# A change to a kernel

A Trainium2 kernel in raw Bass. Each change is traced through the code before it is run; then its result is given, and at the end why.

## The inputs

From the reference program:

~~~python
D_MODEL = 1024
BATCH = 1
SEQ = 128
DEPTH = 2
DEC_BATCH = 1
DEC_SEQ = 256
PAST_LEN = 128
GRID_W = 64
A_HEADS = 4
A_DH = 64
A_DV = 128
B_HEADS = 8
B_DH = 64
NA_ROWS = 8
NA_COLS = 16
C_HEADS = 4
C_DK = 64
C_DV = 128
RET_CHUNK = 128
N_BRANCH = 3
N_EXPERTS = 16
EXPERT_FF = 1024
EC_FACTOR = 2
ROPE_BASE = 10000.0
EPS = 1e-6
Q_BLOCK = 128
NEG_INF = -1e30
A_QK = A_HEADS * 2 * A_DH
A_V = A_HEADS * A_DV
B_W = B_HEADS * B_DH
C_QK = C_HEADS * C_DK
C_V = C_HEADS * C_DV
D_IN = 2 * A_QK + A_V + 3 * B_W + 2 * C_QK + 2 * C_V + N_BRANCH * D_MODEL
kernel_name = 'hybrid_diffusion_trunk_step'
~~~

The reference program's inputs, by name, type and shape:

~~~text
x_prompt: float32 [1, 128, 1024]
x_sample: float32 [1, 256, 1024]
cache_a_k: float32 [1, 2, 128, 4, 2, 64]
cache_a_v: float32 [1, 2, 128, 4, 128]
cache_b_k: float32 [1, 2, 128, 8, 64]
cache_b_v: float32 [1, 2, 128, 8, 64]
state_c_fwd: float32 [1, 2, 4, 64, 128]
state_c_bwd: float32 [1, 2, 4, 64, 128]
c: float32 [1, 1024]
c_ctx: float32 [1024]
w_mod: float32 [2, 1024, 6144]
b_mod: float32 [2, 6144]
norm_mix: float32 [2, 1024]
norm_ffn: float32 [2, 1024]
w_in: float32 [2, 1024, 7680]
diff_lambda: float32 [2, 4, 64]
diff_norm: float32 [2, 512]
na_rpb: float32 [2, 8, 15, 31]
ret_decay: float32 [2, 2, 4]
ret_norm: float32 [2, 512]
w_proj_a: float32 [2, 512, 1024]
w_proj_b: float32 [2, 512, 1024]
w_proj_c: float32 [2, 512, 1024]
w_out: float32 [2, 1024, 1024]
w_router: float32 [2, 1024, 16]
w_exp_gate: float32 [2, 16, 1024, 1024]
w_exp_up: float32 [2, 16, 1024, 1024]
w_exp_down: float32 [2, 16, 1024, 1024]
norm_final: float32 [1024]
~~~

## The kernel

This version passes the check below. Parts that the changes do not touch are left out, as marked.

~~~python
import math
from contextlib import ExitStack
import numpy as np
import concourse.bass as bass
from concourse import mybir
F32 = mybir.dt.float32
ALU = mybir.AluOpType
ACT = mybir.ActivationFunctionType
AX_X = mybir.AxisListType.X
P = 128
D = 1024
KD = D // P
NBLK = 3
T = NBLK * P
CTX = slice(0, P)
LAT = slice(P, T)
DEPTH = 2
GRID_W = 64
# ... lines 19 to 22 left out
NE = 16
CAP_CTX = 2 * P // NE
CAP_LAT = 2 * (T - P) // NE
HALF = P // 2
QUAD = 4
QUADS = NE // QUAD
SLOTS = 32
ROWS = CAP_LAT + CAP_CTX
EPS = 1e-6
SCALE = 64 ** -0.5
NEG = -1e30
SLAB = 512
RING = 4
EXPERT_SLABS = 6
EXPERT_BUFFERS = 9
# ... lines 38 to 43 stand in the diff
_at = 0
for _name, _width in (("ident", P), ("ones", P), ("eps", 1), ("one", 1), ("slot", SLOTS), ("gather_experts", NE),
                      ("cos", 2 * P), ("sin", 2 * P), ("below", P), ("above", P), ("is_below", P), ("is_above", P),
                      ("since", P), ("until", P), ("k_until", 1), ("k_since", 1), ("window", GRID_W)):
    CONST_AT[_name] = (_at, _at + _width)
# ... lines 49 to 52 left out
SPARE = 3
assert CONST_HEAD % 2 == 0 and CONST_COLS - CONST_HEAD + SCALARS >= 3 * SLAB
# ... lines 55 to 89 left out
    layer = np.zeros((DEPTH, 2), np.float32)
    for l in range(DEPTH):
        lam_init = 0.8 - 0.6 * math.exp(-0.3 * l)
        layer[l] = lam_init, 1.0 - lam_init
    return t, layer
def build(nc, x_in, cvec, cache_kT, cache_v, state_in_dram, w_mod, layer_vectors, layer_scalars,
          w_in, rpb_bias, w_pa, w_pb, w_pc, w_out, w_router, w_gate, w_up, w_down, norm_final, const_in,
          y_out, new_ak, new_av, new_bk, new_bv, new_sf, new_sb):
# ... lines 98 to 100 left out
    with ctx:
        ring = sb("ring", [P, RING, KD, SLAB])
        xT = sb("xT", [P, KD, T])
        hT = sb("hT", [P, KD, T])
# ... lines 105 to 112 left out
        final_gain = sb("final_gain", [P, KD])
        square_mem = sb("square", [P, T + SLAB])
        square = square_mem[:, 0:2 * T].rearrange("p (u t) -> p u t", u=2)
        rs = sb("rs", [P, T])
# ... lines 117 to 156 left out
        v_rows = dense[:, 24 * T:24 * T + 9 * SLAB].rearrange("p (m b e) -> p m b e", m=3, b=NBLK)
        assert 24 * T + 9 * SLAB <= DENSE
        vc_rows = merged.rearrange("p k t -> p (k t)")[:, 0:2 * SLAB]
        av_c = merged.rearrange("p k t -> p (k t)")[:, 0:SLAB]
        bv_c = merged.rearrange("p k t -> p (k t)")[:, SLAB:2 * SLAB]
        bias1 = merged.rearrange("p k t -> p (k t)")[:, 2 * SLAB:6 * SLAB].rearrange("p (h n) -> p h n", h=HEADS_B)
        bias = [bias0, bias1]
        ctx_state = bias0.rearrange("p h n -> p (h n)")[:, 0:SLAB].rearrange("p (d c e) -> p d c e", d=2, c=2)
# ... lines 165 to 174 left out
        x_rows = hT[:].rearrange("p k t -> p (k t)").rearrange("p (b d) -> p b d", b=NBLK)
# ... lines 176 to 187 left out
        xgT = dense[:, 4096:4096 + KD * QUAD * ROWS + 16]
        xgT_by_slot = xgT[:, 0:KD * QUAD * ROWS].rearrange("p (k s) -> p k s", s=ROWS)
        assert 4096 + KD * QUAD * ROWS + 16 == DENSE - 8192
        pick = tmp[:, 0, :].rearrange("p (b e s) -> p b e s", b=NBLK, e=QUAD)
        pick_g = tmp[:, 1, :].rearrange("p (b e s) -> p b e s", b=NBLK, e=QUAD)
        pick_gT = rs[:]
        act = flat(state0)
        hid = flat(state1)
        squared = [square[:, 0, :], square[:, 1, :], tmp[:, 1, :], act[:, 0:T]]
# ... lines 197 to 202 stand in the diff
        slot_of = routing[:, NBLK * NE:2 * NBLK * NE].rearrange("p (b e) -> p b e", b=NBLK)
        best = decay_t[:].rearrange("p a h -> p (a h)")[:, 0:16]
        left = square[:, 0, :]
        chosen = square[:, 1, :]
        place = tmp[:, 0, :]
        psum = ctx.enter_context(nc.psum_tensor("psum", [P, 8, SLAB], F32))
        Z = [0, 1]
        S = [2, 3]
        TR = [4, 7]
# ... lines 212 to 217 stand in the diff
            counts.append((s, per_layer))
            return s
        counts = []
        def from_layer(layer):
            def at(s, n):
                return layer * [k for other, k in counts if other is s][0] + n
            return at
        slab_in = [sem(f"slab_in{i}") for i in range(RING)]
        slab_rest = [sem(f"slab_rest{i}") for i in range(RING)]
# ... lines 227 to 233 stand in the diff
        head_in = sem("head_in")
        const_in_sb = sem("const_in_sb")
        vec_in = sem("vec_in")
        small_in = sem("small_in", 16)
        act_link = sem("act_link")
        dve_link = sem("dve_link")
        pool_link = sem("pool_link")
        c_ready = sem("c_ready")
# ... lines 242 to 247 stand in the diff
        values_in = sem("values_in", 16)
        state_in = sem("state_in", 16)
        bias_in = sem("bias_in", 32)
        stored = sem("stored", 32)
# ... lines 252 to 335 left out
        pick_ready = sem("pick_ready", QUADS)
        pick_g_ready = sem("pick_g_ready", QUADS)
        xg_full = sem("xg_full", 4 * QUADS)
        xg_act = sem("xg_act", 2 * QUADS)
        xg_dve = sem("xg_dve", 2 * QUADS)
        ht_full = sem("ht_full", NE)
        ht_read = sem("ht_read", NE)
        pgT_full = sem("pgT_full", QUADS)
        pgT_read = sem("pgT_read", QUADS)
# ... lines 345 to 348 left out
        down_full = sem("down_full", 2 * NE)
        down_act = sem("down_act", NE + 1)
        down_dve = sem("down_dve", NE + 1)
        sc_full = sem("sc_full", KD * QUADS)
        sc_read = sem("sc_read", KD * QUADS)
        V, A_, G, M = nc.vector, nc.scalar, nc.gpsimd, nc.tensor
# ... lines 355 to 374 left out
        EXPERT_ORDER = ([(0, s) for s in range(4)]
# ... lines 376 to 453 left out
        BUFFERS = [expert_buffers(l) for l in range(DEPTH)]
# ... lines 455 to 458 left out
        IN_PLACES = [x for i, x in enumerate(EXPERT_ORDER) if i != SPARE]
        OF_BUFFER = [len([i for i in range(len(IN_PLACES)) if i % EXPERT_BUFFERS == b]) for b in range(EXPERT_BUFFERS)]
        decay_cols = decays[:].rearrange("p c t -> p (c t)")
        SPARE_BLOCKS = ([kc_cols[:, n * SLAB:(n + 1) * SLAB] for n in range(2)] + [decay_cols[:, n * SLAB:(n + 1) * SLAB] for n in range(2)]
                        + [hid] + [const[:, CONST_HEAD + n * SLAB:CONST_HEAD + (n + 1) * SLAB] for n in range(3)])
        def expert_landed(l, i):
            return 16 * (l * OF_BUFFER[i % EXPERT_BUFFERS] + i // EXPERT_BUFFERS + 1)
        def last_in_buffer(b):
            return max(i for i in range(len(IN_PLACES)) if i % EXPERT_BUFFERS == b)
        LAST_DOWN = ((NE - 1, 4), (NE - 1, 5))
        assert EXPERT_ORDER[-2:] == list(LAST_DOWN)
        def whole_slab(x):
            return x.rearrange("p k n -> p (k n)").rearrange("p (k n) -> p k n", k=KD)
        def expert_used(l, i):
            e, s = IN_PLACES[i]
            signal = (gate_h, up_h, down_full)[s // 2]
            return signal, from_layer(l)(signal, 2 * e + s % 2 + 1)
# ... lines 476 to 495 left out
        with nc.Block() as block:
            @block.sync
            def _(sp):
                def load_half(layer, n, part):
                    to, of = slab_into(layer, n), slab_source(layer, n)
                    half = to.shape[1] // 2
                    rows = slice(half * part, half * (part + 1))
                    sp.dma_start(to[:, rows], of[:, rows]).then_inc((slab_in, slab_rest)[part][n % RING], 16)
# ... lines 504 to 508 left out
                sp.dma_start(xT[:], x_in).then_inc(x_loaded, 16)
# ... lines 510 to 517 left out
                for layer in range(DEPTH):
                    at = from_layer(layer)
                    def load_expert(i):
                        e, s = IN_PLACES[i]
                        w = (w_gate, w_up, w_down)[s // 2]
                        sp.dma_start(BUFFERS[layer][i % EXPERT_BUFFERS], w[layer, e, s % 2]).then_inc(expert_in[i % EXPERT_BUFFERS], 16)
                    def load_spare():
                        e, s = EXPERT_ORDER[SPARE]
                        cols = w_up[layer, e, s % 2].rearrange("p k n -> p (k n)")
                        sp.wait_ge(br_read, at(br_read, 3 * KD))
                        sp.wait_ge(c_done, at(c_done, HEADS_C))
                        sp.wait_ge(stored, at(stored, 32))
                        at_block = 0
                        for to in (kc_cols, decay_cols, hid, const[:, CONST_HEAD:CONST_HEAD + 3 * SLAB]):
# ... lines 532 to 543 stand in the diff
                            sp.wait_ge(c_done, at(c_done, HEADS_C))
                            sp.wait_ge(ko_st, at(ko_st, 32))
                            sp.wait_ge(v_stored, at(v_stored, 32))
                        elif i == 4:
                            sp.wait_ge(br_full, at(br_full, 3 * KD))
                        elif i == 8:
                            sp.wait_ge(w_full, at(w_full, KD))
                            sp.wait_ge(stored, at(stored, 32))
# ... lines 552 to 555 left out
                    for n in range(after_first if layer == 0 else 0, len(SLABS[layer])):
                        if n == (after_first + 1 if layer == 0 else RING):
                            if layer == 0:
                                sp.dma_start(const[:, CONST_HEAD:CONST_COLS], const_in[:, CONST_HEAD:]).then_inc(const_in_sb, 16)
                                sp.dma_start(final_gain[:], norm_final).then_inc(const_in_sb, 16)
                            else:
                                sp.wait_ge(chunk_ready, layer)
                                sp.wait_ge(sc_full, layer * KD * QUADS)
# ... lines 564 to 577 left out
                        else:
                            signal, count = expert_used(layer - 1, last_in_buffer(ring_position(layer - 1, n % RING)))
                            sp.wait_ge(signal, count)
                        load_slab(layer, n)
                    for c, (l, j) in enumerate(CHAIN[layer]):
                        buffer_free(CHAIN_AT[c])
                        sp.dma_start(whole_slab(BUFFERS[layer][CHAIN_AT[c]]), w_mod[l, j]).then_inc(chain_in[c], 16)
# ... lines 585 to 587 left out
                    e, s = IN_PLACES[SPLIT]
                    w = (w_gate, w_up, w_down)[s // 2][layer, e, s % 2]
                    sp.wait_ge(w_full, at(w_full, KD - 2))
                    sp.dma_start(BUFFERS[layer][SPLIT][:, 0:2], w[:, 0:2]).then_inc(split_in, 16)
                    buffer_free(SPLIT)
                    sp.dma_start(BUFFERS[layer][SPLIT][:, 2:4], w[:, 2:4]).then_inc(expert_in[SPLIT], 16)
                    for i in [8, 3, 4, 5] + list(range(EXPERT_BUFFERS, len(IN_PLACES))):
                        if i in CHAIN_AT[0:len(CHAIN[layer])]:
                            l, j = CHAIN[layer][CHAIN_AT.index(i)]
                            sp.wait_ge(z_full, f_of("mod", l, j) + 1)
                        elif i < EXPERT_BUFFERS:
                            buffer_free(i)
# ... lines 600 to 613 stand in the diff
            def _(pool):
                link = chain(pool, pool_link)
                def add_squares(layer, mixer):
                    at = from_layer(layer)
# ... lines 618 to 624 left out
                for layer in range(DEPTH):
# ... lines 626 to 629 left out
                    link(G.tensor_tensor(in_decay[:], in_decay[:], c_("is_below").unsqueeze(1).to_broadcast(four), ALU.mult))
                    link(G.tensor_tensor(bwd_decay[:], bwd_decay[:], c_("is_above").unsqueeze(1).to_broadcast(four), ALU.mult))
                    G.tensor_tensor(in_decay[:], in_decay[:], bwd_decay[:], ALU.add).then_inc(in_decay_ready, 1)
                    pool.wait_ge(bias_in, at(bias_in, 32))
                    for b in bias:
                        rows = b.rearrange("p h (r c) -> p (h r) c", c=GRID_W)
                        G.tensor_tensor(rows, rows, c_("window").unsqueeze(1).to_broadcast([P, 32, GRID_W]), ALU.add).then_inc(bias_ready, 1)
# ... lines 637 to 640 left out
                    G.memset(xgT[:, KD * QUAD * ROWS:KD * QUAD * ROWS + 16], 0.0).then_inc(rows_zero, 1)
                    add_squares(layer, 1)
                    pool.wait_ge(up_h, at(up_h, 2))
                    for rows in out_ctx:
                        G.memset(rows, 0.0).then_inc(ctx_zero, 1)
                    add_squares(layer + 1, 0)
            @block.tensor
            def _(pe):
                def norm_part(bank, mixer, k, of_layer=None):
# ... lines 650 to 652 left out
                    M.matmul(psum[:, bank, 0:T], ones, squared[k % 4], start=k == added and k < KD - 1, stop=k == KD - 1).then_inc(sq_summed, 1)
                def norm_added(bank, mixer, of_layer=None):
# ... lines 655 to 657 left out
                    M.matmul(psum[:, bank, 0:T], ones, sum_sq, start=added == KD - 1, stop=False)
                def norm_sum(bank, mixer, of_layer=None):
                    l = layer if of_layer is None else of_layer
                    for k in range(ADDED[l, mixer], KD - 1):
                        norm_part(bank, mixer, k, of_layer)
                    norm_added(bank, mixer, of_layer)
                    norm_part(bank, mixer, KD - 1, of_layer)
                pe.wait_ge(c_ready, 1)
                pe.wait_ge(head_in, 16)
                for layer in range(DEPTH):
# ... lines 668 to 682 left out
                    def mod_slab(l, j):
# ... lines 684 to 692 left out
                        bank = bank_free(f)
# ... lines 694 to 714 left out
                    def z_group(l, g):
# ... lines 716 to 720 left out
                        bank = bank_free(f)
# ... lines 722 to 733 left out
                    def a_norm(l, t):
                        f = f_of("norm", l, t)
                        pe.wait_ge(a_sq, at(a_sq, t + 1))
                        M.matmul(psum[:, bank_free(f), 0:T], ones, square[:, t % 2, :], start=True, stop=True).then_inc(z_full, 1)
# ... lines 738 to 883 left out
                    def c_mean(h):
# ... lines 885 to 889 left out
                        M.matmul(psum[:, TR[0], 0:T], ones, c_raw[:, h % 2, :], start=True, stop=True).then_inc(cmean_full, 1)
                    def c_var(h):
# ... lines 892 to 894 left out
                        M.matmul(psum[:, TR[1], 0:T], ones, square[:, h % 2, :], start=True, stop=True).then_inc(cvar_full, 1)
# ... lines 896 to 928 left out
                    for j in range(KD):
# ... lines 930 to 943 left out
                        if j == 1:
# ... lines 945 to 947 left out
                            for k in range(KD):
                                q = k % 4
                                last = M.matmul(psum[32 * q:32 * q + 32, O[0], 0:2], w_r[:, k, :], modT_all[:, layer, 24 + k, :], start=k < 4, stop=k >= 4)
# ... lines 951 to 955 left out
                    norm_added(TR[0], 1)
                    pe.wait_ge(shift_ready, at(shift_ready, 3))
                    M.matmul(psum[:, O[1], 0:NBLK * NE], ones, router_shift.rearrange("p g e -> p (g e)"), start=True, stop=False)
                    router_part(range(4, KD - 1))
                    norm_part(TR[0], 1, KD - 1)
                    router_part(range(KD - 1, KD)).then_inc(lgT_full, 1)
                    def x_transposed(n):
                        b, half = divmod(n, 2)
                        for q in range(4):
                            last = transpose(psum[:, X_BANKS[n], q * P:(q + 1) * P], xT[:, 4 * half + q, b * P:(b + 1) * P])
# ... lines 966 to 968 left out
                    for b in range(NBLK):
                        last = M.matmul(psum[:, O[1], b * NE:(b + 1) * NE], tmp[:, 1, b * P:(b + 1) * P], c_("gather_experts"), start=False, stop=b == NBLK - 1)
                    last.then_inc(lg_full, 1)
                    pe.wait_ge(rs_ready, at(rs_ready, 2))
                    for b in range(NBLK):
                        last = M.matmul(psum[:, TR[0], 2 * b:2 * b + 2], rs[:, b * P:(b + 1) * P], ident[:, 0:2], start=True, stop=True)
# ... lines 975 to 978 left out
                    for b in range(NBLK):
                        last = transpose(psum[0:NE, TR[1], b * P:(b + 1) * P], aff[:, b, :])
# ... lines 981 to 989 left out
                    for b in range(NBLK):
                        last = transpose(psum[:, TR[0], b * NE:(b + 1) * NE], place[0:NE, b * P:(b + 1) * P])
# ... lines 992 to 996 left out
                    def gather(quad):
# ... lines 998 to 1002 left out
                        if quad >= 2:
                            pe.wait_ge(sc_read, at(sc_read, KD * (quad - 1)))
                        for half in range(2):
                            chunks = range(4 * half, 4 * half + 4)
                            for k in chunks:
                                for b in (1, 2):
                                    last = M.matmul(psum[:, XG[half], (k % 4) * P:(k % 4 + 1) * P], x_rows[:, b, k * P:(k + 1) * P],
                                                    pick[:, b].rearrange("p e s -> p (e s)"), start=b == 1, stop=b == 2)
                            last.then_inc(xg_full, 1)
                            for k in chunks:
# ... lines 1013 to 1020 stand in the diff
                            else:
                                i = IN_PLACES.index((expert, s))
                                w = BUFFERS[layer][i % EXPERT_BUFFERS]
                                pe.wait_ge(expert_in[i % EXPERT_BUFFERS], expert_landed(layer, i))
                                if i == SPLIT:
                                    pe.wait_ge(split_in, at(split_in, 16))
                            if expert % QUAD == 0 and s < 2:
                                pe.wait_ge(xg_act, at(xg_act, 2 * (expert // QUAD) + s + 1))
                                pe.wait_ge(xg_dve, at(xg_dve, 2 * (expert // QUAD) + s + 1))
                            for kk in range(KD // 2):
                                k = (s % 2) * (KD // 2) + kk
                                for half in range(2):
                                    last = M.matmul(psum[HALF * half:HALF * (half + 1), bank, :], lhsT(k),
                                                    SPARE_BLOCKS[2 * kk + half] if spare else w[:, kk, half * SLAB:(half + 1) * SLAB], start=k == 0, stop=k == KD - 1)
                            last.then_inc(signal, 1)
                    def gathered_chunk(expert):
                        def chunk(k):
                            at = (k * QUAD + expert % QUAD) * ROWS
                            return xgT[:, at:at + HALF]
                        return chunk
                    def gate_product(expert):
                        if expert >= 1:
                            pe.wait_ge(silu_ready, at(silu_ready, expert))
                        product(expert, 0, S[0], gate_h, gathered_chunk(expert))
                    def up_product(expert):
                        if expert >= 1:
                            pe.wait_ge(hid_ready, at(hid_ready, expert))
                        else:
                            pe.wait_ge(z_read, ALL_FILLERS[layer])
                        product(expert, 2, S[1], up_h, gathered_chunk(expert))
                    def hidden_transposed(expert):
                        pe.wait_ge(hid_ready, at(hid_ready, expert + 1))
                        if expert >= 1:
                            pe.wait_ge(ht_read, at(ht_read, expert))
                        for q in range(4):
                            last = transpose(psum[:, TR[0], q * P:(q + 1) * P], hid[:, q * P:(q + 1) * P])
                        last.then_inc(ht_full, 1)
                    def down_product(expert):
                        pe.wait_ge(ht_read, at(ht_read, expert + 1))
# ... lines 1060 to 1079 stand in the diff
                        pe.wait_ge(pick_g_ready, at(pick_g_ready, quad + 1))
                        if quad >= 1:
                            pe.wait_ge(sc_read, at(sc_read, KD * quad))
                        for b in range(NBLK):
                            last = transpose(psum[:, SC[3], b * P:(b + 1) * P], pick_g[:, b].rearrange("p e s -> p (e s)"))
                        last.then_inc(pgT_full, 1)
                    def scatter(quad):
                        pe.wait_ge(down_act, at(down_act, QUAD * (quad + 1)))
                        pe.wait_ge(down_dve, at(down_dve, QUAD * (quad + 1)))
                        pe.wait_ge(pgT_read, at(pgT_read, quad + 1))
                        if quad + 1 < QUADS:
                            pe.wait_ge(xg_act, at(xg_act, 2 * (quad + 2)))
                            pe.wait_ge(xg_dve, at(xg_dve, 2 * (quad + 2)))
                        for n in range(KD):
                            if quad == QUADS - 1 and n == 4:
                                pe.wait_ge(down_act, at(down_act, NE + 1))
                                pe.wait_ge(down_dve, at(down_dve, NE + 1))
                            if n >= 4:
                                pe.wait_ge(sc_read, at(sc_read, KD * quad + n - 3))
                            cols = slice((n % 4) * P, (n % 4 + 1) * P)
                            M.matmul(psum[:, SC[n % 4], CTX], out_ctx[n // 4][:, cols], pick_gT[:, CTX], start=True, stop=True)
                            M.matmul(psum[:, SC[n % 4], LAT], out_lat[n // 4][:, cols], pick_gT[:, LAT], start=True, stop=True).then_inc(sc_full, 1)
                    gather(0)
                    gate_product(0)
                    up_product(0)
                    for e in range(NE):
# ... lines 1106 to 1112 stand in the diff
                            picks_transposed(quad)
                        if e + 1 < NE:
                            up_product(e + 1)
                        if nth == 2 and quad + 1 < QUADS:
# ... lines 1117 to 1120 left out
                    scatter(QUADS - 1)
                norm_sum(TR[0], 0, DEPTH)
            @block.scalar
            def _(sc):
                link = chain(sc, act_link)
                def squares(layer, mixer):
                    at = from_layer(layer)
                    first = mixer * KD
                    for k in range(KD):
                        if mixer:
                            sc.wait_ge(w_read, at(w_read, k + 1))
                        elif layer:
                            sc.wait_ge(sc_read, at(sc_read, 0) - KD + k + 1)
# ... lines 1134 to 1137 left out
                        A_.activation(squared[k % 4], xT[:, k, :], ACT.Square).then_inc(sq_ready, 1)
# ... lines 1139 to 1144 left out
                for layer in range(DEPTH):
                    at = from_layer(layer)
                    modT, scale_mix, scale_ffn = modT_all[:, layer], scale_mix_all[:, layer], scale_ffn_all[:, layer]
                    def inverse_rms(bank, n):
                        sc.wait_ge(sq_summed, summed_by(layer, n - 1) + KD - ADDED[layer, n - 1])
                        link(A_.activation(rs[:], psum[:, bank, 0:T], ACT.Ln, scale=1.0 / D, bias=c_("eps")))
                        A_.activation(rs[:], rs[:], ACT.Exp, scale=-0.5).then_inc(rs_ready, 1)
                    def modulate(first, last):
                        for k in range(first, last):
                            if k not in DVE_MODULATES:
                                sc.wait_ge(norm_mul, at(norm_mul, k + 1))
                                for g, cols in enumerate((CTX, LAT)):
                                    last = A_.activation(hT[:, k, cols], hT[:, k, cols], ACT.Identity,
                                                         bias=modT[:, k, g:g + 1], scale=scale_mix[:, k, g:g + 1])
                                last.then_inc(h_act, 1)
                    def read_mod(l, j):
# ... lines 1161 to 1166 left out
                        A_.activation(mod_rows(l, j), psum[:, filler_bank(f), :], ACT.Copy).then_inc(z_read, 1)
                    def read_modT(l, j):
                        f = f_of("modT", l, j)
                        sc.wait_ge(z_full, f + 1)
                        A_.activation(mod_parts(j).rearrange("p (c q g) -> p c q g", c=4, q=4),
                                      psum[:, filler_bank(f), :].rearrange("p (c q w) -> p c q w", c=4, q=4)[:, :, :, 0:2],
                                      ACT.Copy).then_inc(z_read, 1)
                    def read_z(l, g):
# ... lines 1175 to 1177 left out
                        if kind == "rows":
                            mixer = {2: 0, 5: 1, 7: 2}[slab]
                            A_.activation(v_rows[:, mixer, j, :], psum[:, filler_bank(f), :], ACT.Copy).then_inc(z_read, 1)
                        else:
                            chunk = {0: AQ, 1: AK, 3: BQ, 4: BK, 6: CQ, 8: CG}[slab] + j
                            s = SCALE if chunk in (CK, CK + 1) else 1.0
                            A_.activation(zT[:, chunk, :], psum[:, filler_bank(f), 0:T], ACT.Copy, scale=s).then_inc(z_read, 1)
                    def read_norm(l, t):
# ... lines 1186 to 1189 left out
                        A_.activation(tmp[:, t % 2, :], psum[:, Z[f % 2], 0:T], ACT.Ln, scale=1.0 / P, bias=c_("eps")).then_inc(z_read, 1)
                        sc.wait_ge(z_read, f + 1)
                        A_.activation(tmp[:, t % 2, :], tmp[:, t % 2, :], ACT.Exp, scale=-0.5).then_inc(nrs, 1)
# ... lines 1193 to 1259 left out
                    def read_pT(n):
# ... lines 1261 to 1264 left out
                        A_.activation(probsT[:, n % 2, 0, 0:keys], psum[:, TR[0], 0:keys], ACT.Copy).then_inc(pT_act, 1)
                    def read_o(n):
                        mixer, u = divmod(n, UNITS)
                        if u % NBLK == NBLK - 1:
                            c = u // NBLK
                            sc.wait_ge(o_full, at(o_full, n + 1))
                            A_.activation(zT[:, (AQ, BQ)[mixer] + c, :], psum[:, O[c % 2], 0:T], ACT.Copy).then_inc(o_read, 1)
# ... lines 1272 to 1298 left out
                    A_.activation(cg_sig, zT[:, CG:CG + 4, :].rearrange("p c t -> p (c t)"), ACT.Exp, scale=-1.0).then_inc(cg_exp, 1)
                    sc.wait_ge(st_full, at(st_full, 1))
                    A_.activation(ctx_state.rearrange("p d c e -> p (d c e)"), psum[:, TR[0], :], ACT.Copy).then_inc(st_ev, 1)
                    sc.wait_ge(st_ev, at(st_ev, 1))
                    for d, out in enumerate((new_sf, new_sb)):
                        sc.dma_start(out[layer].rearrange("(c i) k e -> (i k) c e", c=2), ctx_state[:, d]).then_inc(stored, 16)
                    for m in range(3 * KD):
# ... lines 1306 to 1309 left out
                        if 3 <= m <= HEADS_C + 2:
# ... lines 1311 to 1314 left out
                            A_.activation(c_rs[:, h % 2, :], psum[:, TR[1], 0:T], ACT.Ln, scale=1.0 / P, bias=c_("eps")).then_inc(crs, 1)
                            sc.wait_ge(crs, at(crs, h + 1))
                            A_.activation(c_rs[:, h % 2, :], c_rs[:, h % 2, :], ACT.Exp, scale=-0.5).then_inc(crs_read, 1)
                        if 1 <= m <= HEADS_C:
# ... lines 1319 to 1322 left out
                            A_.activation(c_raw[:, h % 2, :], psum[:, O[h % 2], 0:T], ACT.Copy).then_inc(co_read, 1)
# ... lines 1324 to 1326 left out
                        A_.activation(gate_e[m % 2], psum[:, Z[1], 0:T], ACT.Exp, scale=-1.0).then_inc(gate_exp, 1)
                    squares(layer, 1)
                    inverse_rms(TR[0], 2)
# ... lines 1330 to 1333 left out
                    A_.activation(rs_columns, psum[:, TR[0], 0:6], ACT.Copy).then_inc(rs_col_read, 1)
                    def read_x(n):
# ... lines 1336 to 1338 left out
                        A_.activation(x_rows[:, b, (n % 2) * 512:(n % 2 + 1) * 512], psum[:, X_BANKS[n], :], ACT.Copy,
                                      scale=rs_columns[:, 2 * b:2 * b + 1]).then_inc(hr_ev, 1)
# ... lines 1341 to 1343 left out
                    sc.wait_ge(stored, at(stored, 32))
                    A_.preload_act_table(ACT.Silu)
                    read(CHAIN_FILL[layer][EARLY_CHAIN[layer]:])
                    def read_gathered(quad):
                        for part in range(2):
                            sc.wait_ge(xg_full, at(xg_full, 4 * quad + 2 * part + 1))
                            for q in range(4):
                                k = 4 * part + q
                                last = A_.activation(xgT_by_slot[:, QUAD * k:QUAD * (k + 1), 0:CAP_LAT],
                                                     psum[:, XG[part], q * P:(q + 1) * P].rearrange("p (e s) -> p e s", s=CAP_LAT), ACT.Identity,
                                                     bias=modT[:, 24 + k, 1:2], scale=scale_ffn[:, k, 1:2])
                            last.then_inc(xg_act, 1)
                    def silu(expert):
                        sc.wait_ge(gate_h, at(gate_h, 2 * expert + 2))
                        if expert >= 1:
                            sc.wait_ge(hid_ready, at(hid_ready, expert))
                        A_.activation(act, psum[:, S[0], :], ACT.Silu).then_inc(silu_ready, 1)
                    read_gathered(0)
                    silu(0)
                    for e in range(NE):
                        quad, nth = divmod(e, QUAD)
                        if e + 1 < NE:
                            silu(e + 1)
# ... lines 1367 to 1374 stand in the diff
                            break
                        sc.wait_ge(down_full, at(down_full, 2 * e + 2))
                        for half in range(2):
                            last = A_.activation(out_lat[half][SLOTS * nth:SLOTS * (nth + 1)], psum[HALF * half:HALF * half + CAP_LAT, TR[1], :], ACT.Copy)
                        last.then_inc(down_act, 1)
                    for part in range(2):
                        sc.wait_ge(down_full, at(down_full, 2 * NE - 1 + part))
# ... lines 1382 to 1390 stand in the diff
            @block.vector
            def _(dve):
                then = chain(dve, dve_link)
                steps = [0, 0]
                def finish_mods(l, first, last):
# ... lines 1396 to 1401 left out
                    then(V.tensor_tensor(modT_all[:, l, cols, :], modT_all[:, l, cols, :],
                                         vecT_all[:, l, cols].unsqueeze(2).to_broadcast([P, n, 2]), ALU.add))
# ... lines 1404 to 1408 left out
                def finish_scale(l, out, rows, gain, chunks=slice(0, KD)):
                    n = chunks.stop - chunks.start
                    return V.scalar_tensor_tensor(out=out[:, l, chunks], in0=modT_all[:, l, rows, :], scalar=1.0,
                                                  in1=vecT_all[:, l, gain].unsqueeze(2).to_broadcast([P, n, 2]), op0=ALU.add, op1=ALU.mult)
                dve.wait_ge(head_in, 16)
                dve.wait_ge(x_loaded, 16)
                for layer in range(DEPTH):
                    at = from_layer(layer)
                    modT, scale_mix, scale_ffn, vecT = modT_all[:, layer], scale_mix_all[:, layer], scale_ffn_all[:, layer], vecT_all[:, layer]
                    def normed():
                        dve.wait_ge(rs_ready, at(rs_ready, 1))
                        def modulated(chunks):
                            for k in chunks:
                                dve.wait_ge(norm_mul, at(norm_mul, k + 1))
                                for g, cols in enumerate((CTX, LAT)):
                                    last = V.tensor_scalar(hT[:, k, cols], hT[:, k, cols], scale_mix[:, k, g:g + 1], modT[:, k, g:g + 1],
                                                           ALU.mult, ALU.add)
                                last.then_inc(h_dve, 1)
                        for k in range(KD):
                            V.tensor_tensor(hT[:, k, :], xT[:, k, :], rs[:], ALU.mult).then_inc(norm_mul, 1)
# ... lines 1429 to 1439 left out
                    def decays():
# ... lines 1441 to 1443 left out
                        prod = rs[:, 0:P].rearrange("p (a d) -> p a d", a=2)
# ... lines 1445 to 1504 left out
                    for t in range(A_STEPS):
# ... lines 1506 to 1508 left out
                        if 1 <= t <= UNITS:
# ... lines 1510 to 1513 left out
                            V.tensor_copy(probsT[:, n % 2, 1, 0:keys], psum[:, TR[1], 0:keys]).then_inc(pT_dve, 1)
# ... lines 1515 to 1522 left out
                    for kind, (b, d) in enumerate(((0, 0), (0, 1), (1, 0), (2, 1))):
                        rows = psum[:, S[b // 2], (b % 2) * 2 * P:(b % 2 + 1) * 2 * P].rearrange("p (h e) -> p h e", h=4)
                        V.tensor_tensor(k_dec[:, kind, :].rearrange("p (h e) -> p h e", h=4), rows,
                                        k_decay[:, d, :].unsqueeze(2).to_broadcast(heads), ALU.mult).then_inc(kr_ev, 1)
                    for d in range(2):
                        for c in range(2):
                            V.tensor_tensor(q_dec[:, d, c, :].rearrange("p (b t) -> p b t", b=2),
                                            zT[:, CQ + c, LAT].rearrange("p (b t) -> p b t", b=2),
                                            q_decay[:, d, c, :].unsqueeze(1).to_broadcast([P, 2, P]), ALU.mult).then_inc(qd_ready, 1)
# ... lines 1532 to 1542 left out
                    for m in range(3 * KD):
                        branch, j = divmod(m, KD)
                        if m < HEADS_C:
# ... lines 1546 to 1549 left out
                            V.tensor_tensor(att[:, m % 2, :].rearrange("p (b t) -> p b t", b=NBLK),
                                            psum[:, S[m % 2], 0:T].rearrange("p (b t) -> p b t", b=NBLK),
                                            in_decay[:, m, :].unsqueeze(1).to_broadcast(blocks), ALU.mult).then_inc(att_ready, 1)
# ... lines 1553 to 1579 left out
                    for g in range(2):
                        V.tensor_tensor(router_scaled[:, g], w_r[:], scale_ffn[:, :, g].unsqueeze(2).to_broadcast([P, KD, 32]), ALU.mult).then_inc(router_ready, 1)
# ... lines 1582 to 1598 left out
                    V.tensor_tensor(tmp[:, 1, CTX], psum[:, O[0], CTX], rs[:, CTX], ALU.mult).then_inc(lgT_read, 1)
                    V.tensor_tensor(tmp[:, 1, LAT], psum[:, TR[1], LAT], rs[:, LAT], ALU.mult).then_inc(lgT_read, 1)
# ... lines 1601 to 1605 left out
                    V.tensor_tensor(aff, logits, per_block[:, 0:3].unsqueeze(2).to_broadcast(wide), ALU.subtract).then_inc(lg_max, 1)
# ... lines 1607 to 1609 left out
                    V.tensor_tensor(aff, aff, per_block[:, 8:11].unsqueeze(2).to_broadcast(wide), ALU.mult).then_inc(aff_ready, 1)
                    dve.wait_ge(affT_full, at(affT_full, 1))
                    rows = slice(0, NE)
# ... lines 1613 to 1635 left out
                    for part, (cols, cap) in enumerate(parts):
                        wait_for(part)
                        V.tensor_tensor(place[rows, cols], place[rows, cols], chosen[rows, cols], ALU.mult).then_inc(slots_ready, 1)
                    dve.wait_ge(slots_tr, at(slots_tr, 1))
                    V.tensor_copy(slot_of, psum[:, TR[0], 0:NBLK * NE].rearrange("p (b e) -> p b e", b=NBLK)).then_inc(slots_ev, 1)
                    dve.wait_ge(slots_ev, at(slots_ev, 1))
                    dve.wait_ge(rows_zero, at(rows_zero, 1))
                    def choose(quad):
# ... lines 1644 to 1648 left out
                        V.tensor_tensor(pick, c_("slot").unsqueeze(1).unsqueeze(1).to_broadcast(shape),
                                        slot_of[:, :, experts].unsqueeze(3).to_broadcast(shape), ALU.is_equal).then_inc(pick_ready, 1)
                        dve.wait_ge(pick_ready, at(pick_ready, quad + 1))
                        V.tensor_tensor(pick_g, pick, aff[:, :, experts].unsqueeze(3).to_broadcast(shape), ALU.mult).then_inc(pick_g_ready, 1)
                    def read_gathered(quad):
                        for part in range(2):
                            dve.wait_ge(xg_full, at(xg_full, 4 * quad + 2 * part + 2))
                            for q in range(4):
                                k = 4 * part + q
                                last = V.tensor_scalar(xgT_by_slot[:, QUAD * k:QUAD * (k + 1), CAP_LAT:ROWS],
                                                       psum[:, XG[2 + part], q * HALF:(q + 1) * HALF].rearrange("p (e s) -> p e s", s=CAP_CTX),
                                                       scale_ffn[:, k, 0:1], modT[:, 24 + k, 0:1], ALU.mult, ALU.add)
                            last.then_inc(xg_dve, 1)
                    def gated(expert):
                        dve.wait_ge(silu_ready, at(silu_ready, expert + 1))
                        dve.wait_ge(up_h, at(up_h, 2 * expert + 2))
                        if expert >= 1:
                            dve.wait_ge(ht_full, at(ht_full, expert))
                        V.tensor_tensor(hid, act, psum[:, S[1], :], ALU.mult).then_inc(hid_ready, 1)
                    def residual(quad):
                        for n in range(KD):
                            dve.wait_ge(sc_full, at(sc_full, KD * quad + n + 1))
                            for g, cols in enumerate((CTX, LAT)):
                                last = V.scalar_tensor_tensor(out=xT[:, n, cols], in0=psum[:, SC[n % 4], cols], scalar=modT[:, 40 + n, g:g + 1],
                                                              in1=xT[:, n, cols], op0=ALU.mult, op1=ALU.add)
                            last.then_inc(sc_read, 1)
# ... lines 1675 to 1677 left out
                    for e in range(NE):
# ... lines 1679 to 1686 left out
                        if nth == 1:
                            dve.wait_ge(pgT_full, at(pgT_full, quad + 1))
                            V.tensor_copy(pick_gT, psum[:, SC[3], 0:T]).then_inc(pgT_read, 1)
                            if quad + 1 < QUADS:
# ... lines 1691 to 1693 left out
                        if nth == 2 and quad + 1 < QUADS:
# ... lines 1695 to 1697 left out
                        dve.wait_ge(down_full, at(down_full, 2 * e + 2))
                        if e == 0:
                            dve.wait_ge(ctx_zero, at(ctx_zero, 2))
                        for half in range(2):
                            last = V.tensor_copy(out_ctx[half][SLOTS * nth:SLOTS * nth + CAP_CTX], psum[HALF * half + CAP_LAT:HALF * half + ROWS, TR[1], :])
                        last.then_inc(down_dve, 1)
                    for part in range(2):
                        dve.wait_ge(down_full, at(down_full, 2 * NE - 1 + part))
# ... lines 1706 to 1718 stand in the diff
         ("new_c_bwd", (1, DEPTH, HEADS_C, 64, 128))]
def kernel(**inputs):
    import numpy as _np
    import concourse.bacc as _bacc
# ... lines 1723 to 1736 left out
    w_in_cols[:, :, 0:2 * SLAB] = w_in_cols[:, :, 0:2 * SLAB].reshape(DEPTH, D, 16, 64)[..., ROPE_ORDER].reshape(DEPTH, D, 2 * SLAB)
# ... lines 1738 to 1744 left out
    def slabs(w, n):
        d, rows, cols = w.shape
        return w.reshape(d, rows // P, P, n, cols // n).transpose(0, 3, 2, 1, 4)
    def expert_slabs(w):
        return w.reshape(DEPTH, NE, 2, KD // 2, P, D).transpose(0, 1, 2, 4, 3, 5)
    def down_slabs(w):
        rows = _np.array(expert_slabs(w))
        columns = w[:, NE - 1].reshape(DEPTH, KD, P, 2, SLAB).transpose(0, 3, 2, 1, 4)
        rows[:, NE - 1] = columns.reshape(DEPTH, 2, P, KD // 2, D)
        return rows
    def out_slabs(w):
        columns = w.reshape(DEPTH, KD, P, 2, 2, SLAB // 2).transpose(0, 3, 2, 4, 1, 5)
        return columns.reshape(DEPTH, 2, P, KD, SLAB)
    feeds = [
# ... lines 1759 to 1771 left out
        ("w_up", expert_slabs(a["w_exp_up"])), ("w_down", down_slabs(a["w_exp_down"])),
# ... lines 1773 to 1796 left out
~~~

## The check

Each version is built for the chip and then run in the instruction-level simulator with its race detector on. The run must end, and the outputs must be finite and agree with the reference within bounds. A version can fail by a data race, a semaphore race, a deadlock, NaN or inf, wrong values, a read of memory that it has not written, or a refusal by the build. The simulator fills memory that was never written with NaN and refuses most reads of bytes that still belong to an earlier tile.

## Change 1, to the kernel above

~~~diff
--- before.py
+++ after.py
@@ -38,6 +38,7 @@
 CHAIN_MODS = 3
 ADDED = {(0, 0): 4, (0, 1): 7, (1, 0): 4, (1, 1): 7, (2, 0): 4}
 BEGUN = (4, 2)
+GAIN_BY_ACT = (6, 7)
 DVE_MODULATES = (3, 6, 7)
 DENSE = 3 * KD * SLAB + 1552
 CONST_AT = {}
@@ -197,6 +198,7 @@
         router_scaled = flat(hT)[:, 0:2 * KD * 32].rearrange("p (g k e) -> p g k e", g=2, k=KD)
         router_shift = w_r[:].rearrange("p k e -> p (k e)")[:, 0:NBLK * NE].rearrange("p (g e) -> p g e", g=NBLK)
         hidT = square_mem[:, T:T + SLAB].rearrange("p (q h s) -> p q h s", q=4, h=2)
+        last_hidT = act.rearrange("p (q h s) -> p q h s", q=4, h=2)
         out_lat = [kc_cols[:, half * SLAB:(half + 1) * SLAB] for half in range(2)]
         out_ctx = [flat(q_decay), flat(in_decay)]
         aff = routing[:, 0:NBLK * NE].rearrange("p (b e) -> p b e", b=NBLK)
@@ -212,6 +214,7 @@
         O = [5, 6]
         X_BANKS = S + Z + O
         XG = [Z[0], Z[1], O[0], O[1]]
+        LAST_BANKS = [S[1], TR[0]]
         SC = [Z[0], Z[1], O[0], O[1]]
         def sem(name, per_layer=0):
             s = ctx.enter_context(nc.semaphore(name))
@@ -227,7 +230,7 @@
         spare_in = sem("spare_in", 64)
         split_in = sem("split_in", 16)
         expert_in = [sem(f"expert_in{i}") for i in range(EXPERT_BUFFERS)]
-        last_rest = sem("last_rest", 16)
+        last_rest = [sem(f"last_rest{i}", 16) for i in range(2)]
         chain_in = [sem(f"chain_in{i}") for i in range(CHAIN_MODS)]
         rows_in = sem("rows_in")
         x_loaded = sem("x_loaded")
@@ -242,6 +245,8 @@
         z_full = sem("z_full")
         z_read = sem("z_read")
         y_ready = sem("y_ready")
+        y_act = sem("y_act")
+        y_dve = sem("y_dve")
         top_link = [sem("top_link_ctx"), sem("top_link_lat")]
         router_in = sem("router_in", 16)
         keys_in = sem("keys_in", 16)
@@ -532,12 +537,12 @@
                             width = to.shape[1]
                             sp.dma_start(to, cols[:, at_block:at_block + width]).then_inc(spare_in, 16)
                             at_block += width
-                    def load_last():
+                    def load_last(i):
+                        part = i - (len(IN_PLACES) - 2)
                         for half in range(2):
-                            i = len(IN_PLACES) - 1
                             rows = slice(half * KD // 2, (half + 1) * KD // 2)
-                            signal = (expert_in[i % EXPERT_BUFFERS], last_rest)[half]
-                            sp.dma_start(whole_slab(BUFFERS[layer][i % EXPERT_BUFFERS])[:, rows], whole_slab(w_down[layer, NE - 1, 1])[:, rows]).then_inc(signal, 16)
+                            signal = (expert_in[i % EXPERT_BUFFERS], last_rest[part])[half]
+                            sp.dma_start(whole_slab(BUFFERS[layer][i % EXPERT_BUFFERS])[:, rows], whole_slab(w_down[layer, NE - 1, part])[:, rows]).then_inc(signal, 16)
                     EARLY = 3
                     def buffer_free(i):
                         if i < EARLY:
@@ -600,14 +605,14 @@
                         else:
                             signal, count = expert_used(layer, i - EXPERT_BUFFERS)
                             sp.wait_ge(signal, count)
-                        if i == len(IN_PLACES) - 1:
-                            load_last()
+                        if i >= len(IN_PLACES) - 2:
+                            load_last(i)
                         else:
                             load_expert(i)
-                for k in range(KD):
-                    sp.wait_ge(y_ready, k + 1)
-                    sp.dma_start(y_out[:, k, :], xT[:, k, :]).then_inc(stored, 16)
-                sp.wait_ge(stored, 32 * DEPTH + 16 * KD)
+                for n in range(KD // 2):
+                    sp.wait_ge(y_ready, n + 1)
+                    sp.dma_start(y_out[:, 2 * n:2 * n + 2, :], hT[:, 2 * n:2 * n + 2, :]).then_inc(stored, 16)
+                sp.wait_ge(stored, 32 * DEPTH + 8 * KD)
                 sp.wait_ge(v_stored, 32 * DEPTH)
                 sp.wait_ge(ko_st, 32 * DEPTH)
             @block.gpsimd
@@ -1013,8 +1018,10 @@
                                 last = M.matmul(psum[:, XG[2 + half], (k % 4) * HALF:(k % 4 + 1) * HALF], x_rows[:, 0, k * P:(k + 1) * P],
                                                 pick[:, 0, :, 0:CAP_CTX], start=True, stop=True)
                             last.then_inc(xg_full, 1)
-                    def product(expert, s0, bank, signal, lhsT):
+                    def product(expert, s0, bank, signal, lhsT, between=None):
                         for s in (s0, s0 + 1):
+                            if between and s > s0:
+                                between()
                             spare = EXPERT_ORDER[SPARE] == (expert, s)
                             if spare:
                                 pe.wait_ge(spare_in, at(spare_in, 64))
@@ -1060,20 +1067,19 @@
                         if expert >= 1:
                             pe.wait_ge(down_act, at(down_act, expert))
                             pe.wait_ge(down_dve, at(down_dve, expert))
-                        product(expert, 4, TR[1], down_full, lambda k: hidT[:, k % 4, k // 4, :])
+                        product(expert, 4, TR[1], down_full, lambda k: hidT[:, k % 4, k // 4, :],
+                                (lambda: hidden_transposed(NE - 1)) if expert == NE - 2 else None)
                     def last_down_product():
                         pe.wait_ge(ht_read, at(ht_read, NE))
-                        pe.wait_ge(down_act, at(down_act, NE - 1))
-                        pe.wait_ge(down_dve, at(down_dve, NE - 1))
                         for part in range(2):
                             i = IN_PLACES.index(LAST_DOWN[part])
                             w = whole_slab(BUFFERS[layer][i % EXPERT_BUFFERS])
                             pe.wait_ge(expert_in[i % EXPERT_BUFFERS], expert_landed(layer, i))
                             for k in range(KD):
-                                if part and k == KD // 2:
-                                    pe.wait_ge(last_rest, at(last_rest, 16))
+                                if k == KD // 2:
+                                    pe.wait_ge(last_rest[part], at(last_rest[part], 16))
                                 for side in range(2):
-                                    last = M.matmul(psum[HALF * side:HALF * (side + 1), TR[1 - part], 0:SLAB // 2], hidT[:, k % 4, k // 4, :],
+                                    last = M.matmul(psum[HALF * side:HALF * (side + 1), LAST_BANKS[part], 0:SLAB // 2], last_hidT[:, k % 4, k // 4, :],
                                                     w[:, k, side * SLAB // 2:(side + 1) * SLAB // 2], start=k == 0, stop=k == KD - 1)
                             last.then_inc(down_full, 1)
                     def picks_transposed(quad):
@@ -1106,7 +1112,8 @@
                         quad, nth = divmod(e, QUAD)
                         if e + 1 < NE:
                             gate_product(e + 1)
-                        hidden_transposed(e)
+                        if e + 1 < NE:
+                            hidden_transposed(e)
                         if nth == 0 and quad:
                             scatter(quad - 1)
                         if nth == 1:
@@ -1367,8 +1374,12 @@
                         if e + 2 == NE:
                             sc.wait_ge(silu_ready, at(silu_ready, NE))
                             A_.preload_act_table_set("natural_log_exp_and_others")
-                        sc.wait_ge(ht_full, at(ht_full, e + 1))
-                        A_.activation(hidT.rearrange("p q h s -> p (q h s)"), psum[:, TR[0], :], ACT.Copy).then_inc(ht_read, 1)
+                        if e + 1 < NE:
+                            sc.wait_ge(ht_full, at(ht_full, e + 1))
+                            A_.activation(hidT.rearrange("p q h s -> p (q h s)"), psum[:, TR[0], :], ACT.Copy).then_inc(ht_read, 1)
+                        if e + 2 == NE:
+                            sc.wait_ge(ht_full, at(ht_full, NE))
+                            A_.activation(act, psum[:, TR[0], :], ACT.Copy).then_inc(ht_read, 1)
                         if nth == 2 and quad + 1 < QUADS:
                             read_gathered(quad + 1)
                         if e + 1 == NE:
@@ -1382,9 +1393,11 @@
                         for side in range(2):
                             cols = slice(side * SLAB // 2, (side + 1) * SLAB // 2)
                             last = A_.activation(out_lat[part][SLOTS * (QUAD - 1):SLOTS * QUAD, cols],
-                                                 psum[HALF * side:HALF * side + CAP_LAT, TR[1 - part], 0:SLAB // 2], ACT.Copy)
+                                                 psum[HALF * side:HALF * side + CAP_LAT, LAST_BANKS[part], 0:SLAB // 2], ACT.Copy)
                         last.then_inc(down_act, 1)
                     squares(layer + 1, 0)
+                for k in GAIN_BY_ACT:
+                    A_.activation(hT[:, k, :], xT[:, k, :], ACT.Copy, scale=final_gain[:, k:k + 1]).then_inc(y_act, 1)
                 sc.wait_ge(sq_summed, summed_by(DEPTH, 1))
                 link(A_.activation(rs[:], psum[:, TR[0], 0:T], ACT.Ln, scale=1.0 / D, bias=c_("eps")))
                 A_.activation(rs[:], rs[:], ACT.Exp, scale=-0.5).then_inc(rs_ready, 1)
@@ -1706,13 +1719,19 @@
                         for side in range(2):
                             cols = slice(side * SLAB // 2, (side + 1) * SLAB // 2)
                             last = V.tensor_copy(out_ctx[part][SLOTS * (QUAD - 1):SLOTS * (QUAD - 1) + CAP_CTX, cols],
-                                                 psum[HALF * side + CAP_LAT:HALF * side + ROWS, TR[1 - part], 0:SLAB // 2])
+                                                 psum[HALF * side + CAP_LAT:HALF * side + ROWS, LAST_BANKS[part], 0:SLAB // 2])
                         last.then_inc(down_dve, 1)
                     residual(QUADS - 1)
+                dve.wait_ge(sc_read, DEPTH * KD * QUADS)
+                for k in range(KD - len(GAIN_BY_ACT)):
+                    V.tensor_scalar(hT[:, k, :], xT[:, k, :], final_gain[:, k:k + 1], None, ALU.mult).then_inc(y_dve, 1)
                 dve.wait_ge(rs_ready, 2 * DEPTH + 1)
-                for k in range(KD):
-                    V.scalar_tensor_tensor(out=xT[:, k, :], in0=xT[:, k, :], scalar=final_gain[:, k:k + 1], in1=rs[:],
-                                           op0=ALU.mult, op1=ALU.mult).then_inc(y_ready, 1)
+                dve.wait_ge(y_dve, KD - len(GAIN_BY_ACT))
+                for n in range(KD // 2):
+                    if 2 * n + 2 > KD - len(GAIN_BY_ACT):
+                        dve.wait_ge(y_act, 2 * n + 2 - KD + len(GAIN_BY_ACT))
+                    pair = hT[:, 2 * n:2 * n + 2, :]
+                    V.tensor_tensor(pair, pair, rs[:].unsqueeze(1).to_broadcast([P, 2, T]), ALU.mult).then_inc(y_ready, 1)
 _OUTS = [("y_prompt", (1, P, D)), ("y_sample", (1, T - P, D)), ("new_a_k", (1, DEPTH, P, HEADS_A, 2, 64)),
          ("new_a_v", (1, DEPTH, P, HEADS_A, 128)), ("new_b_k", (1, DEPTH, P, HEADS_B, 64)),
          ("new_b_v", (1, DEPTH, P, HEADS_B, 64)), ("new_c_fwd", (1, DEPTH, HEADS_C, 64, 128)),
~~~

### Trace

1. The hunks in order.
 - `GAIN_BY_ACT = (6, 7)`: a new constant.
 - `last_hidT`: a view of `act` (state0, 512 columns).
 - `LAST_BANKS = [S[1], TR[0]]`: banks 3 and 4. The old `TR[1 - part]` was banks 7 and 4.
 - `last_rest` becomes two semaphores; `y_act` and `y_dve` are new.
 - `load_last(i)`: both last slabs arrive in halves.
 - Sync tail: four stores of chunk pairs from `hT`.
 - `product` gets `between`; expert 14's down product puts `hidden_transposed(15)` between its halves; `last_down_product` drops two waits.
 - PE loop: no transpose at e=15.
 - ScalarE: at e=14 it also copies bank 4 into `act`; last readers use `LAST_BANKS`; the gain for chunks 6 and 7 goes to `hT`.
 - VectorE: last reads from `LAST_BANKS`; gain for chunks 0 to 5, then four paired multiplies by `rs`.

2. Slab loads. `EXPERT_ORDER` has 16*6 = 96 entries, so `IN_PLACES` has 95 and the last two are i=93 and 94. Parts are 0 and 1, buffers 3 and 4. `EXPERT_ORDER[-2:] == list(LAST_DOWN)` ties these to (15,4) and (15,5). Each first half adds 16 to `expert_in`, which is what `expert_landed` counts; each second half adds 16 to its own `last_rest[part]`. PE waits for that at k=4 in both parts, where row 4 of the slab is first read. `half * KD // 2` gives rows 0:4 and 4:8. `down_slabs` stores expert 15 as two column slabs of [P, 8, 512], which `whole_slab` recovers. Neither semaphore mixes two in-flight DMAs in this use. `at(last_rest[part], 16)` finds its count by identity, since each was made with per-layer count 16. Closed.

3. Can the next owner of buffer 3 or 4 overwrite an unfinished half? Next-layer ring loads wait on `expert_used(layer - 1, last_in_buffer(...))`, for buffer 3 `down_full` 31; buffer 4 (`dense_0`) is next written by ScalarE's `read_z`, behind the next layer's `z_full`. Those increments follow matmuls that had waited for both halves. Closed.

4. Does the moved transpose deadlock? PE at e=14 issues `gate_product(15)`, `hidden_transposed(14)`, `up_product(15)`, then down s=4, then `hidden_transposed(15)`, then s=5. The transpose waits `hid_ready` 16 and `ht_read` 15.
 `ht_read` 15: ScalarE at e=14 runs silu(15), then waits `ht_full` 15, already issued, and copies to `hidT`. It does not wait for `down_full` 30 first.
 `hid_ready` 16: `gated(15)` needs `silu_ready` 16, `up_h` 32 and `ht_full` 15, all issued before down s=4. What remains is where VectorE calls it. If only in iteration 15, it would stand behind that engine's wait for `down_full` 30, which s=5 supplies, and a cycle would form. The call is in left-out lines. The printed sequence on ScalarE, `silu(0)` before the loop and `silu(e + 1)` inside it, and on PE, `up_product(e + 1)` before down(e), fits a call one expert ahead; that placement is not printed, so this remains a residual risk and not a finding.

5. ScalarE at e=14 continues: wait `ht_full` 16, copy bank 4 into `act`, `ht_read` 16. PE supplies `ht_full` 16 before s=5, so this wait precedes no needed ScalarE work; `down_full` 30 is waited afterwards. Does the write overtake a reader of `act`? The reader is `gated(15)`, which raised `hid_ready` 16 before the transpose, which raised `ht_full` 16. Ordered. At e=15 neither copy runs and the loop breaks. The count per layer is 15 + 1 = 16 = NE for both `ht_full` and `ht_read`.

6. Down product 14 itself. Bank 7 accumulates k=0..3, then four transposes write bank 4, then k=4..7 continue without start. A start clears bits only in its own bank, as the Trainium skill's PSUM page says, so bank 7's partial sum survives. `hidT` still holds expert 14, since expert 15 now goes to `act`. `hid` is rewritten for 15 only after `ht_full` 15. `down_full` goes 29, 30.

7. Last down product. `ht_read` 16 means bank 4 was read and `last_hidT` is written in full: 4*2*64 = 512 columns. Part 0 writes bank 3; its last reader was `gated(15)`, covered by `hid_ready` 16, which PE waited on. Part 1 writes bank 4, freed by `ht_read` 16. The dropped `down_act`/`down_dve` 15 waits protected bank 7, no longer written here. Is bank 7 or `out_lat` left unprotected afterwards? `scatter(3)` waits for both at 16, and at n=4 for 17, before PE proceeds to the next layer. Closed.

8. Bank collisions. CAP_LAT is 32 and ROWS 48. ScalarE reads partitions 0:32 and 64:96, VectorE 32:48 and 96:112: different quadrants. While they read bank 3, PE writes bank 4. Part readiness is `down_full` 31 and 32. The readers use the same `LAST_BANKS[part]` and columns 0:256.

9. `act` is also `squared[3]`. Could `squares(layer + 1, 0)` overwrite it while part 1 reads `last_hidT`? For k=3 ScalarE waits `sc_read` 32*(layer+1) - 8 + 4, which follows VectorE's read of scatter(3), n=3. The last down product precedes `scatter(QUADS - 1)` on PE, since its `down_act` 16 depends on part 0. The call to `last_down_product` is in left-out lines, but both parts are one function, so part 1 also precedes the scatter. The Trainium skill states that matmuls start and complete in program order. Closed. A reload of state0 for layer 1 lies in left-out lines; it already had to follow the `squared[3]` uses, which come later than this read.

10. Gain on VectorE. `dve.wait_ge(sc_read, 64)`: 2*8*4 = 64, the residual's last completion, so `xT` has landed, respecting the Vector page's same-engine warning. `hT` aliases `x_rows`, last read by gather(3), which precedes scatter(3) on PE; `sc_full` carries that order. Chunks 0..5 raise `y_dve` to 6.

11. Gain on ScalarE. It follows `squares(2, 0)`, whose k=7 wait is `sc_read` 64-8+8 = 64. Hence chunks 6 and 7 of `xT` and the `hT` reuse are ordered. Who orders `final_gain` for ScalarE? Its DMA raises `const_in_sb`. VectorE read this tensor in the old tail, with only the `rs_ready` wait between the residual and the read; so its DMA wait lies earlier or arrives through ScalarE. Either supplies an order to ScalarE: through `sc_read` 64, or from its own earlier knowledge, unless it came through PE's late sum; no printed line suggests that. Copy with a per-partition scale is already used with `rs_columns`.

12. Final multiply. `rs_ready` reaches 2*2+1 = 5. n=0,1,2 touch chunks 0..5, covered by `y_dve` 6. For n=3, 8 > 6, so the wait is `y_act` 8-8+2 = 2, exactly two increments. The broadcast [P, 2, T] matches the pair; all operands are SBUF tensors starting at partition 0. In-place elements align one to one. `tensor_scalar` with a pointer scalar and None is a one-op form whose default arguments are not printed.

13. Stores. `y_ready` 1..4 each release chunks 2n:2n+2 of `hT`. The final wait is 32*2 + 8*8 = 128; stores give 64 + 4*16 = 128. All layer waits on `stored` need at most 64, reached before the tail. `xT` is no longer overwritten, so nothing else depends on it.

14. Weighing. Every printed count closes. The riskiest new access is the ScalarE write of expert 15's transposed hidden block into `act`; it closes by `sc.wait_ge(ht_full, at(ht_full, NE))` before it and `sc_read` before the next square into `act`. The remaining doubt is a deadlock if the hidden call of `gated(15)` sits behind `down_full` 30. A pass is forecast.

Verdict before the run: it passes the check (chance of passing: 87 in 100).

### Result

The version passed the check. It also gave the right result on a Trainium2 chip.

## Why change 1 passed

A near version failed with a data race:

~~~text
RaceCondition: Single-core race (core 0)
READ(xT) without proper synchronization with prior op WRITE(xT) which is DVE instruction #1219, but this READ is only synchronized with DVE instructions through #1218.
Prior Instruction I-10300 : DVE TensorScalarPtr wait:S[sc_full]>=61 out=[dt.float32@xT_set+1536:[[3072, 128], [1, 128]]] in=[dt.float32@psum_set:[[4096, 128], [1, 128]], dt.float32@modT_set+184:[[192, 128], [1, 1]], dt.float32@xT_set+1536:[[3072, 128], [1, 128]]] op0=AluOpType.mult reverse0=False op1=AluOpType.add reverse1=False apply_transpose=False is_tensor_scalar_addr=False is_scalar_tensor_tensor=True is_tensor_tensor_scan=False negate_second_output=False 
[cut]
~~~

From that version to this one:

~~~diff
--- before.py
+++ after.py
@@ -1723,4 +1723,5 @@
                         last.then_inc(down_dve, 1)
                     residual(QUADS - 1)
+                dve.wait_ge(sc_read, DEPTH * KD * QUADS)
                 for k in range(KD - len(GAIN_BY_ACT)):
                     V.tensor_scalar(hT[:, k, :], xT[:, k, :], final_gain[:, k:k + 1], None, ALU.mult).then_inc(y_dve, 1)
~~~

The place where it could most easily break is the new gain loop on VectorE. It reads `xT` right after `residual(QUADS - 1)` wrote it on the same engine. `dve.wait_ge(sc_read, DEPTH * KD * QUADS)` waits for 2*8*4 = 64, the completion of the last residual chunk.

The near version differs only in that line. Its message names a prior write with `sc_full` >= 61, which is 32 + 24 + 4 + 1, so layer 1, quad 3, n = 4; offset 1536 = 4*384 is chunk 4. Chunks 0 to 3 were covered indirectly. VectorE waited for `sc_full` 64, and PE's n = 7 matmul had waited for `sc_read` 32 + 24 + 4 = 60. That reaches #1218, and chunk 4's first write is #1219. The cut message does not name the reader; it is likely the `tensor_scalar` with k = 4.

The rule comes from the Trainium skill's VectorE page: program order and the DRAIN do not make a same-engine read after write safe. The message enforces it.

Before the change, the tail read `xT` only after `rs_ready` 5. That follows ScalarE's squares, whose k = 7 wait is `sc_read` 64. The early gain no longer has that cover. The near version on a chip: not run.

The trace in hindsight. The forecast was right. Step 10 decided it: it gives the `sc_read` 64 wait as what lets `xT` land and cites the same-engine warning. It did not work out that chunks 0 to 3 were already covered through PE. Step 4 left open where `gated(15)` is called, step 9 rested on the unprinted call of `last_down_product` and an unprinted reload of state0, and step 11 guessed at the wait for `final_gain`. The simulator pass settles these for the checker, as it does the unprinted defaults of `tensor_scalar` in step 12. Step 14 named the write into `act` as riskiest, while the near version failed at the gain read.

To carry over. When a VectorE read is moved ahead of a wait that used to follow the same engine's writes, count which of those writes the remaining waits prove complete, indirect ones through PE included, and if they stop short of the last write, require a wait that covers it, such as one on its own semaphore, or an explicit drain.
